# A change to a kernel

A Trainium2 kernel in Tile. Each change is traced through the code before it is run; then its result is given, and at the end why.

## The inputs

From the reference program:

~~~python
D_MODEL = 1024
BATCH = 1
SEQ = 256
DEPTH = 2
DEC_BATCH = 1
DEC_SEQ = 64
PAST_LEN = 256
CHUNK = 64
HEAD_DIM = 64
A_HEADS = D_MODEL // (2 * HEAD_DIM)
B_HEADS = D_MODEL // (2 * HEAD_DIM)
A_WIDTH = A_HEADS * HEAD_DIM
B_WIDTH = B_HEADS * HEAD_DIM
MIX_WIDTH = A_WIDTH + B_WIDTH
A_PAST_CHUNKS = 8
A_PAST = A_PAST_CHUNKS * CHUNK
A_BAND = A_PAST + CHUNK
REL_CLIP = 128
N_REL = 2 * REL_CLIP + 1
IDX_HEADS = 8
IDX_DIM = 64
TOPK_MAX = 256
Q_BLOCK = CHUNK
ROPE_THETA = 10000.0
D_FF = 4 * D_MODEL
LN_EPS = 1e-5
DN_ALPHA = (2 * DEPTH) ** 0.25
DN_BETA = (8 * DEPTH) ** -0.25
IN_SIZES = (A_WIDTH, A_WIDTH, A_WIDTH, B_WIDTH, B_WIDTH, B_WIDTH, IDX_HEADS * IDX_DIM, IDX_DIM, IDX_HEADS)
IN_WIDTH = 3 * A_WIDTH + 3 * B_WIDTH + IDX_HEADS * IDX_DIM + IDX_DIM + IDX_HEADS
kernel_name = 'hybrid_chunkband_dsa_streaming_encoder_step'
_drawn_inputs = setup_inputs
def setup_inputs(seed: int = 0) -> dict:
    key = jax.random.key(seed)
    ks = jax.random.split(key, 20)
    f32 = jnp.float32
    a_keep = min(A_PAST, PAST_LEN)
    x_prompt = jax.random.normal(ks[0], (BATCH, SEQ, D_MODEL), f32)
    x_sample = jax.random.normal(ks[1], (DEC_BATCH, DEC_SEQ, D_MODEL), f32)
    cache_a_k = jax.random.normal(ks[2], (DEPTH, DEC_BATCH, a_keep, A_HEADS, HEAD_DIM), f32)
    cache_a_v = jax.random.normal(ks[3], (DEPTH, DEC_BATCH, a_keep, A_HEADS, HEAD_DIM), f32) * DN_BETA
    cache_b_k = jax.random.normal(ks[4], (DEPTH, DEC_BATCH, PAST_LEN, B_HEADS, HEAD_DIM), f32)
    cache_b_v = jax.random.normal(ks[5], (DEPTH, DEC_BATCH, PAST_LEN, B_HEADS, HEAD_DIM), f32) * DN_BETA
    cache_b_kidx = jax.random.normal(ks[6], (DEPTH, DEC_BATCH, PAST_LEN, IDX_DIM), f32)
    v_a0 = 2 * A_WIDTH
    v_b0 = 3 * A_WIDTH + 2 * B_WIDTH
    col_scale = jnp.ones((IN_WIDTH,), f32).at[v_a0:v_a0 + A_WIDTH].set(DN_BETA).at[v_b0:v_b0 + B_WIDTH].set(DN_BETA)
    w_in = jax.random.normal(ks[7], (DEPTH, D_MODEL, IN_WIDTH), f32) * D_MODEL ** -0.5 * col_scale
    rel_bias = jax.random.normal(ks[8], (DEPTH, A_HEADS, N_REL), f32) * 0.5
    w_out = jax.random.normal(ks[9], (DEPTH, MIX_WIDTH, D_MODEL), f32) * MIX_WIDTH ** -0.5 * DN_BETA
    ln1_g = 1.0 + 0.05 * jax.random.normal(ks[10], (DEPTH, D_MODEL), f32)
    ln1_b = 0.02 * jax.random.normal(ks[11], (DEPTH, D_MODEL), f32)
    w_up = jax.random.normal(ks[12], (DEPTH, D_MODEL, D_FF), f32) * D_MODEL ** -0.5 * DN_BETA
    w_down = jax.random.normal(ks[13], (DEPTH, D_FF, D_MODEL), f32) * D_FF ** -0.5 * DN_BETA
    ln2_g = 1.0 + 0.05 * jax.random.normal(ks[14], (DEPTH, D_MODEL), f32)
    ln2_b = 0.02 * jax.random.normal(ks[15], (DEPTH, D_MODEL), f32)
    return {'x_prompt': x_prompt, 'x_sample': x_sample,
            'cache_a_k': cache_a_k, 'cache_a_v': cache_a_v,
            'cache_b_k': cache_b_k, 'cache_b_v': cache_b_v, 'cache_b_kidx': cache_b_kidx,
            'w_in': w_in, 'rel_bias': rel_bias, 'w_out': w_out,
            'ln1_g': ln1_g, 'ln1_b': ln1_b, 'w_up': w_up, 'w_down': w_down,
            'ln2_g': ln2_g, 'ln2_b': ln2_b}
def setup_inputs(seed=0):
    import zlib
    import numpy as np
    out = dict(_drawn_inputs(seed))
    spreads = {}
    factors = {'cache_a_k': 4.623, 'cache_a_v': 3.633, 'rel_bias': 4.458}
    for name, (base, spread) in spreads.items():
        noise = np.random.default_rng([zlib.crc32(name.encode()), seed]).standard_normal(out[name].shape)
        drawn = base * np.exp(spread * noise) if base else spread * noise
        out[name] = __import__('jax').numpy.asarray(drawn.astype(out[name].dtype))
    for name, factor in factors.items():
        out[name] = (out[name] * factor).astype(out[name].dtype)
    return out
~~~

## The kernel

This version passes the check below.

~~~python
from contextlib import ExitStack
from functools import partial
import numpy as np
import concourse.bass as bass
import concourse.tile as tile
from concourse import mybir
from concourse._compat import with_exitstack
from concourse.masks import make_identity
F32 = mybir.dt.float32
F32R = mybir.dt.float32r
AF = mybir.ActivationFunctionType
ALU = mybir.AluOpType
P = 128
DEPTH = 2
D = 1024
KD = D // P
TP = 256
TS = 64
T = TP + TS
TX = T + 2
HD = 64
NPAIR = 4
NKEY = 320
PAST = 256
DFF = 4096
NF = DFF // P
ALPHA = (2 * DEPTH) ** 0.25
EPS = 1e-5
WI_SCALE = float(np.float32((8 * 64) ** -0.5))
NEG = -1.0e30
TAKEN = -3.0e38
BARRED = -1.0e38
N_UNIT = 67
N_FIRST = 3
FIRST_W = 72 + 2 * P
N_DIST = 447
AHEAD = 4
N_DEFER = 7
N_OUTER = 2
N_SIDE = 4
N_WARM = 6
N_TAIL = 4
STORE = 10.0
TOKENS = slice(0, P), slice(P, 2 * P), slice(T - P, T)
WAIT = [{"lo": 3.4, "rope": 4.6, "scores": 3.4, "peaks": 0.0, "exps": 1.0, "normalise": 5.6, "turn": 3.0,
         "output": 2.0, "finish": 4.0, "value": 5.2, "keys": 6.0, "dots": 10.8, "clip": 0.0, "weigh": 0.2,
         "pick": 4.0, "a": 5.8, "measure": 6.6, "hidden": 4.4, "na": 3, "nb": 1, "pa": 0, "pb": 1, "turn_a": 8.2,
         "apply": 2.6, "renew": 6.2, "renew2": 1.2},
        {"lo": 3.4, "rope": 6.6, "scores": 5.6, "peaks": 0.0, "exps": 2.6, "normalise": 4.2, "turn": 25.8,
         "output": 3.8, "finish": 3.2, "value": 9.2, "keys": 3.0, "dots": 2.8, "clip": 0.0, "weigh": 2.8,
         "pick": 2.2, "a": 0.0, "measure": 3.2, "hidden": 4.0, "na": 2, "nb": 0, "pa": 0, "pb": 0, "turn_a": 5.0,
         "apply": 2.2, "renew": 8.6, "renew2": 1.2}]
IN_NAMES = ["ki0 qi0 qi3 qi2 qi1 qa0 qa1 va2 ka0 va1 ka1 va3 va0 ka3 qa3 ka2 qa2 qb0 kb0 qb3 kb3 qb1 kb1 kb2 qb2 "
            "vb2 vb3 vb1 vb0",
            "va1 va3 va2 va0 qa1 ka1 ka0 qa0 ki0 qi2 qi1 qi0 kb3 qi3 kb1 qa2 ka2 ka3 qa3 kb0 qb2 kb2 qb1 qb0 qb3 "
            "vb1 vb2 vb3 vb0"]
W_IN_ORDER = [[(n[:2], int(n[2])) for n in names.split()] for names in IN_NAMES]
W_IN_AT = {"qa": 0, "ka": 512, "va": 1024, "qb": 1536, "kb": 2048, "vb": 2560, "qi": 3072}
KI_AT = 3584
N_IN = len(W_IN_ORDER[0])
LAYER_UNITS = N_IN + 8 + 32 + 32
OUT_K_ORDER = list(range(8))
NEXT = 3 * 0.136
TURNED = np.concatenate([np.arange(h + 16 * b, h + 16 * b + 16) for b in range(2) for h in (0, HD // 2)])
PARTNER = [p ^ 16 for p in range(32)]
HALVES = [(h, slice(64 * h, 64 * h + 64)) for h in range(2)]
@with_exitstack
def encoder_step(ctx: ExitStack, tc: tile.TileContext, a: dict):
    nc = tc.nc
    ctx.enter_context(tc.manual_schedule())
    const = ctx.enter_context(tc.tile_pool(name="const", bufs=1))
    sb = ctx.enter_context(tc.tile_pool(name="sb", bufs=1))
    ps = ctx.enter_context(tc.tile_pool(name="ps", bufs=1, space=bass.MemoryType.PSUM))
    def ct(shape, name, dt=F32):
        return const.tile(shape, dt, name=name, tag=name)
    uid = [0]
    def st(shape, tag, bufs, dt=F32):
        uid[0] += 1
        return sb.tile(shape, dt, name=f"{tag}_{uid[0]}", tag=tag, bufs=bufs)
    def acc(tag, bufs):
        uid[0] += 1
        return ps.tile([P, 512], F32, name=f"{tag}_{uid[0]}", tag=tag, bufs=bufs)
    def main_acc():
        return acc("mm", 8 - N_SIDE)
    held = [0]
    def side_banks(n, fn, *args):
        if held[0] + n > N_SIDE:
            later(NEXT, fn, *args)
            return None
        held[0] += n
        return [acc("at", N_SIDE) for _ in range(n)]
    def release(n):
        held[0] -= n
    def unit(dt=F32, w=T):
        return st([P, 3 * P], "u", N_UNIT, dt)[:, :w]
    def temp(tag, bufs):
        return st([P, T], tag, bufs)
    clock = [0.0]
    agenda = []
    def later(dt, fn, *args):
        agenda.append((clock[0] + dt, len(agenda), fn, args))
    def advance(dt):
        clock[0] += dt
        while agenda:
            i = min(range(len(agenda)), key=lambda i: agenda[i][0])
            if agenda[i][0] > clock[0]:
                break
            _, _, fn, args = agenda.pop(i)
            fn(*args)
    def put(out, t):
        later(STORE, nc.sync.dma_start, out, t)
    def flush():
        while agenda:
            advance(NEXT)
    units = []
    for i in range(DEPTH):
        at_ki = W_IN_ORDER[i].index(("ki", 0))
        units += [(i, None if s == at_ki else s - (s > at_ki)) for s in range(LAYER_UNITS)]
    raw = {}
    split = {}
    at = {"raw": 0, "split": 0}
    def load_raw(i):
        l, c = units[i]
        if c is None:
            t = st([P, 2, KD, P], "raw", 3)
            nc.sync.dma_start(t[:, 0, :, :72], a["w_ki"][l])
            raw[i] = t[:, 0, :, :72]
        elif c % 2 == 0:
            t = st([P, 2, KD, P], "raw", 3)
            if i == N_FIRST:
                for n in range(2):
                    nc.sync.dma_start(t[:, n], a["w_all"][l, c // 2, :, n])
            else:
                nc.sync.dma_start(t, a["w_all"][l, c // 2])
            raw[i] = t[:, 0]
            raw[i + 1] = t[:, 1]
    def need_raw(upto):
        while at["raw"] <= min(upto, len(units) - 1):
            load_raw(at["raw"])
            at["raw"] += 1
    def prefetch(upto):
        while at["split"] <= min(upto, len(units) - 1):
            i = at["split"]
            while i not in raw:
                advance(NEXT)
            w = raw.pop(i)
            n = w.shape[2]
            hi = st([P, KD, P], "wh", 5, F32R)[:, :, :n]
            lo = st([P, KD, P], "wl", 5, F32R)[:, :, :n]
            nc.scalar.activation(hi, w, AF.Copy)
            split[i] = (hi, lo)
            at["split"] += 1
            later(WAIT[l]["lo"], split_rest, i, hi, lo, w)
    def split_rest(i, hi, lo, w):
        nc.vector.tensor_tensor(lo, w, hi.bitcast(F32), op=ALU.subtract)
        whole.add(i)
        if units[i][1] is None or units[i][1] % 2:
            need_raw(i + 3)
    def until(ready):
        while not ready():
            advance(NEXT)
    def mm3(out, i, k, xh, xl, first, last):
        until(lambda: i in whole)
        hi, lo = split[i]
        nc.tensor.matmul(out, hi[:, k], xh, start=first, stop=False)
        nc.tensor.matmul(out, hi[:, k], xl, start=False, stop=False)
        nc.tensor.matmul(out, lo[:, k], xh, start=False, stop=last)
        advance(NEXT)
    x = ct([P, KD, T], "x")
    ident = ct([P, P], "ident")
    mean_w = ct([P, P], "mean_w")
    eps = ct([P, 1], "eps")
    rope = ct([P, 4, T], "rope")
    ln = ct([P, DEPTH, 4, KD], "ln")
    nc.gpsimd.memset(mean_w, -1.0 / D)
    xs = [(unit(F32R), unit(F32R)) for _ in range(KD)]
    fw = [unit(w=FIRST_W) for _ in range(KD)]
    fh, fl = st([P, KD, FIRST_W], "rh", 1, F32R), st([P, KD, FIRST_W], "rl", 1, F32R)
    for i, (c0, c1) in enumerate(((0, 72), (72, 72 + P), (72 + P, FIRST_W))):
        split[i] = fh[:, :, c0:c1], fl[:, :, c0:c1]
    at["raw"], at["split"] = N_FIRST, N_FIRST
    whole = set(range(N_FIRST))
    cuts = [slice(0, 1), slice(1, 2)] + [slice(k, k + 2) for k in range(2, KD, 2)]
    for k in range(2):
        nc.scalar.dma_start(fw[k], a["w_first"][:, k])
    for g in cuts:
        nc.sync.dma_start(x[:, g], a["xT"][:, g])
        for k in range(max(g.start, 2), g.stop):
            nc.sync.dma_start(fw[k], a["w_first"][:, k])
    need_raw(3)
    nc.sync.dma_start(rope, a["rope"])
    need_raw(5)
    nc.sync.dma_start(ln, a["ln"])
    make_identity(nc, ident)
    nc.gpsimd.memset(eps, EPS)
    warm = main_acc()
    for _ in range(N_WARM):
        nc.tensor.matmul(warm[:, :P], mean_w, mean_w, start=True, stop=True)
    for k in range(KD):
        nc.scalar.activation(xs[k][0], x[:, k], AF.Copy)
        if k == 0:
            nc.vector.tensor_copy(fh[:, k], fw[k])
        else:
            nc.scalar.activation(fh[:, k], fw[k], AF.Copy)
        nc.vector.tensor_tensor(xs[k][1], x[:, k], xs[k][0].bitcast(F32), op=ALU.subtract)
        nc.vector.tensor_tensor(fl[:, k], fw[k], fh[:, k].bitcast(F32), op=ALU.subtract)
    fresh = set(range(KD))
    rh, rl = [st([P, KD, FIRST_W], t, 1, F32R)[:, :, :TX] for t in ("rh", "rl")]
    stats = []
    def project(i, defer, *uses):
        prefetch(i + len(uses) - 1 + AHEAD)
        accs = []
        for n in range(len(uses)):
            accs.append(main_acc()[:split[i + n][0].shape[2]])
        for k in range(KD):
            until(lambda: k in (norm.ready if defer else fresh))
            if i == 0:
                for part, of in ((0, 0), (0, 1), (1, 0)):
                    for n, p in enumerate(accs):
                        nc.tensor.matmul(p[:, :T], split[n][part][:, k], xs[k][of], start=k == 0 and part + of == 0,
                                         stop=k == KD - 1 and part == 1)
                advance(N_FIRST * NEXT)
                continue
            for n, p in enumerate(accs):
                if defer:
                    mm3(p[:, :TX], i + n, k, rh[:, k], rl[:, k], k == 0, k == KD - 1)
                else:
                    mm3(p[:, :T], i + n, k, *xs[k], k == 0, k == KD - 1)
        def settle(p, use):
            if not stats:
                later(NEXT, settle, p, use)
                return
            n = p.shape[0]
            mu, rstd = stats
            c, u = st([P, 1], "c", 6)[:n], temp("z", 3)[:n]
            nc.vector.scalar_tensor_tensor(u, mu[:n], p[:, T:T + 1], p[:, :T], op0=ALU.mult, op1=ALU.add)
            nc.vector.tensor_copy(c, p[:, T + 1:TX])
            nc.vector.tensor_tensor(u, u, rstd[:n], op=ALU.mult)
            later(NEXT, use, (u, c))
        for p, use in zip(accs, uses):
            if defer:
                settle(p, use)
            else:
                use((p[:, :T], None))
    def evacuate(dst, src, scale=1.0):
        s, b = src
        if b is None:
            nc.scalar.activation(dst, s, AF.Copy, scale=scale)
        elif scale != 1.0:
            nc.vector.tensor_scalar(dst, s, b, scale, op0=ALU.add, op1=ALU.mult)
        else:
            nc.scalar.activation(dst, s, AF.Identity, bias=b, scale=scale)
    def rotate(t, f, c):
        sw = unit()
        nc.vector.stream_shuffle(sw, f, PARTNER)
        nc.vector.tensor_tensor(t, f, rope[:, c], op=ALU.mult)
        nc.vector.tensor_tensor(sw, sw, rope[:, c + 1], op=ALU.mult)
        nc.vector.tensor_tensor(t, t, sw, op=ALU.add)
    def roped(t, src, c, out, then):
        f = unit()
        evacuate(f, src)
        def turn():
            rotate(t, f, c)
            if out is not None:
                put(out, t)
            then()
        later(WAIT[l]["rope"], turn)
    def value(v, src, out, then):
        f = unit()
        evacuate(f, src)
        put(out, f)
        def turn():
            got = side_banks(1, turn)
            if not got:
                return
            pt = got[0]
            release(1)
            for c, n in ((0, P), (1, P), (2, TS)):
                nc.tensor.transpose(pt[:n, c * P:(c + 1) * P], f[:, c * P:c * P + n], ident)
            nc.scalar.activation(v[:, 0:2], pt[:, 0:2 * P].rearrange("p (c d) -> p c d", c=2), AF.Copy)
            nc.scalar.activation(v[:TS, 2], pt[:TS, 2 * P:3 * P], AF.Copy)
            then()
        later(WAIT[l]["value"], turn)
    def bias_tiles(l, j):
        e = a["rel"]
        bp, bs = [unit(w=3 * P) for _ in range(2)], unit()
        for h in range(2):
            off = e.offset + (l * 8 + 2 * j + h) * N_DIST
            for dst, at0, n, m in ((bp[h][:, 0:P], 192, P, P), (bp[h][:, P:], 64, P, 2 * P),
                                   (bs[64 * h:64 * h + 64], 0, TS, NKEY)):
                nc.gpsimd.dma_start(dst, bass.AP(tensor=e.tensor, offset=off + at0, ap=[[1, n], [1, m]]))
        return bp, bs
    def sample_blocks(f, at, keep):
        other = f[:, (at + 64 if keep == 0 else at - 64):][:, :64]
        here = f[:, at:at + 64]
        mine, rest = HALVES[keep][1], HALVES[1 - keep][1]
        nc.gpsimd.tensor_copy(other[rest], here[rest])
        nc.gpsimd.memset(here[rest], 0.0)
        nc.gpsimd.memset(other[mine], 0.0)
    class Pair:
        def __init__(self, l, br, j, add):
            self.qf, self.k, self.v = unit(w=3 * P), unit(), unit(w=3 * P).rearrange("p (c d) -> p c d", c=3)
            self.o = unit(F32R), unit(F32R)
            self.flip = br == "a"
            self.q = self.qf[:, 64:] if self.flip else self.qf[:, :T]
            self.qs = self.qf[:, :P] if self.flip else self.qf[:, 2 * P:]
            nc.gpsimd.memset(self.v[TS:, 2], 0.0)
            self.add = add
            self.kc, self.vc = unit(w=PAST), unit(w=PAST).rearrange("p (c d) -> p c d", c=2)
            nc.gpsimd.dma_start(self.kc, a["kc" + br][l, j])
            nc.gpsimd.dma_start(self.vc, a["vc" + br][l, j])
            self.cols = (slice(192, T), slice(64, 192), slice(0, 64)) if self.flip else (
                slice(0, P), slice(P, 2 * P), slice(TP, T))
            self.have = set()
            self.done = False
        def got(self, what):
            self.have.add(what)
            if what == "q":
                sample_blocks(self.qf, 64 if self.flip else 2 * P, 1 if self.flip else 0)
            if what in "qk" and {"q", "k"} <= self.have:
                later(WAIT[l]["scores"], self.scores)
            if {"v", "p"} <= self.have:
                later(WAIT[l]["output"], self.output)
        def scores(self):
            if not self.add:
                later(NEXT, self.scores)
                return
            q, k = self.q, self.k
            t0, t1, ts = self.cols
            banks = side_banks(3, self.scores)
            if not banks:
                return
            for t, c0, c1 in ((t0, 0, P), (t1, P, 3 * P)):
                for h, r in HALVES:
                    nc.tensor.matmul(banks[h][:, c0:c1], q[r, t], k[r, 0:c1 - c0], start=True, stop=True)
            for keys, c0, c1 in ((self.kc, 0, PAST), (k[:, TP:T], PAST, NKEY)):
                nc.tensor.matmul(banks[2][:, c0:c1], self.qs, keys, start=True, stop=True)
            if self.flip:
                for b in self.add[0]:
                    nc.gpsimd.memset(b[64:P, 64:P], NEG)
                    nc.gpsimd.memset(b[64:P, 5 * 64:6 * 64], NEG)
            later(WAIT[l]["peaks"], self.peaks, banks)
        def peaks(self, banks):
            add_p, add_s = self.add
            self.sp = [unit(w=3 * P) for _ in range(2)]
            self.ss = unit()
            self.mx, self.sums = st([P, 5], "mx", 3), st([P, 5], "sums", 3)
            self.parts = []
            for h in range(2):
                for c0, c1 in ((0, P), (P, 3 * P)):
                    self.parts.append((self.sp[h][:, c0:c1], banks[h][:, c0:c1], add_p[h][:, c0:c1]))
            self.parts.append((self.ss, banks[2][:, :NKEY], add_s))
            for i, (dst, s, add) in enumerate(self.parts):
                nc.vector.tensor_tensor_reduce(dst, s, add, scale=1.0, scalar=-3.0e38, op0=ALU.add, op1=ALU.max,
                                               accum_out=self.mx[:, i:i + 1])
            release(3)
            nc.vector.tensor_scalar(self.mx, self.mx, -1.0, None, op0=ALU.mult)
            later(WAIT[l]["exps"], self.exps)
        def exps(self):
            for i, (p, _, _) in enumerate(self.parts):
                nc.scalar.activation(p, p, AF.Exp, bias=self.mx[:, i:i + 1], scale=1.0,
                                     accum_out=self.sums[:, i:i + 1])
            later(WAIT[l]["normalise"], self.normalise)
        def normalise(self):
            nc.vector.reciprocal(self.sums, self.sums)
            for i, (p, _, _) in enumerate(self.parts):
                if i < WAIT[l]["na" if self.flip else "nb"]:
                    nc.scalar.activation(p, p, AF.Copy, scale=self.sums[:, i:i + 1])
                else:
                    nc.vector.tensor_scalar(p, p, self.sums[:, i:i + 1], None, op0=ALU.mult)
            later(WAIT[l]["turn_a" if self.flip else "turn"], self.turn)
        def turn(self):
            banks = side_banks(3, self.turn)
            if not banks:
                return
            release(3)
            self.pt = []
            for h, (p, t) in enumerate(zip((*self.sp, self.ss), banks)):
                pt = unit(w=3 * P)
                if h == 2:
                    nc.gpsimd.memset(pt[TS:, 2 * P:], 0.0)
                for c, n in ((0, P), (1, P), (2, P if h < 2 else TS)):
                    nc.tensor.transpose(t[:n, c * P:(c + 1) * P], p[:, c * P:c * P + n], ident)
                if h < WAIT[l]["pa" if self.flip else "pb"]:
                    nc.vector.tensor_copy(pt, t[:, :3 * P])
                elif h < 2:
                    nc.scalar.activation(pt, t[:, :3 * P], AF.Copy)
                else:
                    nc.scalar.activation(pt[:, :2 * P], t[:, :2 * P], AF.Copy)
                    nc.scalar.activation(pt[:TS, 2 * P:], t[:TS, 2 * P:3 * P], AF.Copy)
                self.pt.append(pt)
            self.got("p")
        def output(self):
            t0, t1, ts = self.cols
            got = side_banks(1, self.output)
            if not got:
                return
            v, vc, pt, p = self.v, self.vc, self.pt, got[0]
            for t, c, n, first, last in ((t0, 0, 0, True, True), (t1, 0, 1, True, False), (t1, 1, 2, False, True)):
                for h, r in HALVES:
                    nc.tensor.matmul(p[r, t], v[:, c, r], pt[h][:, n * P:(n + 1) * P], start=first, stop=last)
            for c, vals in enumerate((vc[:, 0], vc[:, 1], v[:, 2])):
                for h, r in HALVES:
                    nc.tensor.matmul(p[r, ts], vals[:, r], pt[2][:, c * P + 64 * h:c * P + 64 * h + 64],
                                     start=c == 0, stop=c == 2)
            later(WAIT[l]["finish"], self.finish, p)
        def finish(self, p):
            pv = p[:, T - 1::-1] if self.flip else p[:, :T]
            nc.scalar.activation(self.o[0], pv, AF.Copy)
            nc.vector.tensor_tensor(self.o[1], pv, self.o[0].bitcast(F32), op=ALU.subtract)
            release(1)
            self.done = True
    class Index:
        def __init__(self, l):
            self.l = l
            self.qf = [unit(w=3 * P) for _ in range(4)]
            self.q = [q[:, :T] for q in self.qf]
            self.kx = unit(w=PAST)
            nc.gpsimd.dma_start(self.kx, a["kidx"][l])
            self.mask = []
            self.k = self.w = None
            self.weighed = 0
        def keys(self, src):
            self.kw, self.kd = unit(), unit()
            evacuate(self.kw[:72], src)
            for h in range(2):
                nc.scalar.activation(self.kd[64 * h:64 * h + 64], self.kw[0:64], AF.Copy)
            later(WAIT[l]["keys"], self.turn)
        def turn(self):
            self.k = unit()
            rotate(self.k, self.kd, 0)
            put(a["o_ki"][self.l], self.k[0:64])
            self.weights()
        def weights(self):
            got = side_banks(1, self.weights)
            if not got:
                return
            release(1)
            kw, pw = self.kw, got[0]
            i8 = ident[64:72, 64:72]
            for c in range(2):
                nc.tensor.matmul(pw[:, 8 * c:8 * c + 8], kw[64:72, c * P:(c + 1) * P], i8, start=True, stop=True)
            for h, r in HALVES:
                nc.tensor.matmul(pw[r, 16:20], kw[64:72, TP:T], i8[:, h::2], start=True, stop=True)
            self.w = st([P, 20], "wi", 1)
            nc.vector.tensor_scalar(self.w, pw[:, 0:20], WI_SCALE, None, op0=ALU.mult)
            self.sp, self.ss = unit(w=3 * P), unit()
            self.cuts = ((self.sp, 0, P), (self.sp, P, 3 * P), (self.ss, 0, NKEY))
        def got(self, j):
            sample_blocks(self.qf[j], 2 * P, 0)
            later(WAIT[l]["dots"], self.dots, j)
        def dots(self, j):
            if self.k is None:
                later(NEXT, self.dots, j)
                return
            q, k = self.q[j], self.k
            banks = side_banks(3, self.dots, j)
            if not banks:
                return
            for c0, c1, t in ((0, P, slice(0, P)), (P, 3 * P, slice(P, 2 * P))):
                for h, r in HALVES:
                    nc.tensor.matmul(banks[h][:, c0:c1], q[r, t], k[r, 0:c1 - c0], start=True, stop=True)
            for keys, c0, c1 in ((self.kx, 0, PAST), (k[:, TP:T], PAST, NKEY)):
                nc.tensor.matmul(banks[2][:, c0:c1], self.qf[j][:, 2 * P:], keys, start=True, stop=True)
            later(WAIT[l]["clip"], self.clip, j, banks)
        def clip(self, j, banks):
            parts = [unit(w=3 * P), unit(w=3 * P), unit()]
            for r, p in zip(parts, banks):
                nc.scalar.activation(r, p[:, :r.shape[1]], AF.Relu)
            release(3)
            later(WAIT[l]["weigh"], self.weigh, j, parts)
        def weigh(self, j, parts):
            if self.w is None:
                later(NEXT, self.weigh, j, parts)
                return
            for h in range(2):
                for i in range(3 if h == 0 else 2):
                    sc, c0, c1 = self.cuts[i]
                    n = 8 * i + (j if i == 2 else 2 * j + h)
                    w, r = self.w[:, n:n + 1], parts[2 if i == 2 else h][:, c0:c1]
                    if self.weighed == 0 and h == 0:
                        nc.vector.tensor_scalar(sc[:, c0:c1], r, w, None, op0=ALU.mult)
                    else:
                        nc.vector.scalar_tensor_tensor(sc[:, c0:c1], r, w, sc[:, c0:c1], op0=ALU.mult, op1=ALU.add)
            self.weighed += 1
            if self.weighed == 4:
                nc.vector.memset(self.sp[0:64, 64:P], BARRED)
                nc.vector.memset(self.sp[0:64, 5 * 64:6 * 64], BARRED)
                other = unit()
                for h, r in HALVES:
                    nc.scalar.activation(other[r], self.ss[64 - 64 * h:128 - 64 * h], AF.Copy)
                later(NEXT, self.fold, other)
        def fold(self, other):
            nc.vector.tensor_tensor(self.ss, self.ss, other, op=ALU.add)
            self.pick(0)
        def pick(self, n):
            now = [c for c, rounds in zip(self.cuts, (8, 8, 10)) if n < rounds]
            tops = [st([P, 8], "m8", 4) for _ in now]
            for m8, (sc, c0, c1) in zip(tops, now):
                nc.vector.max(m8, sc[:, c0:c1])
            for m8, (sc, c0, c1) in zip(tops, now):
                nc.vector.match_replace(out=sc[:, c0:c1], in_to_replace=m8, in_values=sc[:, c0:c1], imm_value=TAKEN)
            if n < 9:
                later(WAIT[l]["pick"], self.pick, n + 1)
                return
            for sc in (self.sp, self.ss):
                nc.vector.tensor_scalar(sc, sc, -2.0e38, NEG, op0=ALU.is_gt, op1=ALU.mult)
            self.mask += [(self.sp, self.sp), self.ss]
    class Norm:
        def __init__(self, l, which, ahead):
            self.g, self.b = ln[:, l, 2 * which], ln[:, l, 2 * which + 1]
            self.ahead = ahead
            self.s1, self.s2 = temp("s1", 1), temp("s2", 1)
            self.left = KD
            self.ready = set()
            self.done = set()
            if ahead:
                gb = ln[:, l, 2 * which:2 * which + 2].rearrange("p a k -> p k a")
                nc.scalar.activation(rh[:, :, T:TX], gb, AF.Copy)
                nc.vector.tensor_tensor(rl[:, :, T:TX], gb, rh[:, :, T:TX].bitcast(F32), op=ALU.subtract)
        def add(self, m, psum):
            r = x[:, m]
            nc.vector.scalar_tensor_tensor(r, r, ALPHA, psum, op0=ALU.mult, op1=ALU.add)
            if self.ahead:
                nc.scalar.activation(rh[:, m, :T], r, AF.Copy, scale=self.g[:, m:m + 1])
            sq = self.s2 if self.left == KD and m == 0 else temp("sq", 2)
            nc.scalar.activation(sq, r, AF.Square)
            later(NEXT, self.sum, m, sq)
        def sum(self, m, sq):
            r = x[:, m]
            if self.ahead:
                nc.vector.scalar_tensor_tensor(rl[:, m, :T], r, self.g[:, m:m + 1], rh[:, m, :T].bitcast(F32),
                                               op0=ALU.mult, op1=ALU.subtract)
            self.ready.add(m)
            if self.left == KD:
                nc.vector.tensor_copy(self.s1, r)
            else:
                nc.vector.tensor_tensor(self.s1, self.s1, r, op=ALU.add)
                nc.vector.tensor_tensor(self.s2, self.s2, sq, op=ALU.add)
            self.left -= 1
            if self.ahead and not self.left:
                later(WAIT[l]["measure"], self.measure)
        def measure(self):
            got = side_banks(2, self.measure)
            if not got:
                return
            release(2)
            pm, pe = got
            nc.tensor.matmul(pm[:, :T], mean_w, self.s1, start=True, stop=True)
            nc.tensor.matmul(pe[:, :T], mean_w, self.s2, start=True, stop=True)
            self.mu, self.rstd = temp("mu", 1), temp("rstd", 1)
            nc.scalar.activation(self.rstd, pm[:, :T], AF.Square)
            nc.scalar.activation(self.mu, pm[:, :T], AF.Copy)
            nc.vector.tensor_tensor(self.rstd, pe[:, :T], self.rstd, op=ALU.add)
            nc.scalar.activation(self.rstd, self.rstd, AF.Sqrt, bias=eps, scale=-1.0)
            nc.vector.reciprocal(self.rstd, self.rstd)
            stats[:] = [self.mu, self.rstd]
        def apply(self, k, to=None):
            r = x[:, k:k + 2]
            for s, op in ((self.mu, ALU.add), (self.rstd, ALU.mult)):
                nc.vector.tensor_tensor(r, r, s[:, None].to_broadcast([P, 2, T]), op=op)
            later(WAIT[l]["apply"], self.scale, k, to)
        def scale(self, k0, to):
            for k in (k0, k0 + 1):
                g, b = self.g[:, k:k + 1], self.b[:, k:k + 1]
                nc.scalar.activation(x[:, k], x[:, k], AF.Identity, bias=b, scale=g)
                self.done.add(k)
            if to is not None:
                for k in (k0, k0 + 1):
                    nc.scalar.activation(to[k][0], x[:, k], AF.Copy)
                later(WAIT[l]["apply"], self.rest, k0, to)
        def rest(self, k0, to):
            for k in (k0, k0 + 1):
                nc.vector.tensor_tensor(to[k][1], x[:, k], to[k][0].bitcast(F32), op=ALU.subtract)
                fresh.add(k)
    class LastNorm(Norm):
        def __init__(self, l, which):
            super().__init__(l, which, False)
            self.rg = st([P, KD, FIRST_W], "rh", 1)[:, :, :T]
            self.g_row = st([P, KD, FIRST_W], "rl", 1)[0:1, 0:4].rearrange("p k t -> p (k t)")[:, :D]
            nc.sync.dma_start(self.g_row, a["g_last"])
            self.ones = unit(w=P)
            nc.gpsimd.memset(self.ones, 1.0)
        def add(self, m, psum):
            if m < KD - 1:
                super().add(m, psum)
            else:
                self.finish(psum)
        def sum(self, m, sq):
            super().sum(m, sq)
            nc.scalar.activation(self.rg[:, m], x[:, m], AF.Copy, scale=self.g[:, m:m + 1])
        def finish(self, psum):
            m, g, b, rg = KD - 1, self.g, self.b, self.rg
            r, sq = x[:, m], temp("sq", 2)
            on_pe = range(N_TAIL)
            pc, pm, pr = side_banks(3, None)
            banks = {}
            def centre(k, part):
                if part == 0:
                    banks[k] = main_acc()[:, :T]
                    nc.tensor.matmul(banks[k], ident, rg[:, k], start=True, stop=False)
                else:
                    nc.tensor.matmul(banks[k], self.g_row[:, k * P:(k + 1) * P], mu, start=False, stop=True)
            def gather(c0, part, first=False, last=False):
                for i, t in enumerate(TOKENS):
                    nc.tensor.matmul(pc[:, c0 + i:c0 + i + 1], part[:, t], mean_w[:, 0:1], start=first and i == 0,
                                     stop=last and i == 2)
            gather(3, self.s2, first=True)
            centre(0, 0)
            nc.vector.scalar_tensor_tensor(r, r, ALPHA, psum, op0=ALU.mult, op1=ALU.add)
            nc.scalar.activation(sq, r, AF.Square)
            nc.vector.tensor_tensor(self.s1, self.s1, r, op=ALU.add)
            gather(0, self.s1)
            gather(3, sq, last=True)
            nc.tensor.matmul(pm[:, :T], mean_w, self.s1, start=True, stop=True)
            mu, w, v = temp("mu", 1)[0:1], st([P, 3], "mx", 3), st([P, 3], "sums", 3)
            nc.scalar.activation(w, pc[:, 0:3], AF.Square)
            nc.scalar.activation(rg[:, m], r, AF.Copy, scale=g[:, m:m + 1])
            nc.vector.tensor_tensor(v, pc[:, 3:6], w, op=ALU.add)
            nc.scalar.activation(v, v, AF.Sqrt, bias=eps, scale=-1.0)
            nc.scalar.activation(mu, pm[0:1, :T], AF.Copy)
            off_pe = [k for k in range(KD) if k not in on_pe]
            def take_mean(k):
                nc.vector.scalar_tensor_tensor(rg[:, k], pm[:, :T], g[:, k:k + 1], rg[:, k], op0=ALU.mult, op1=ALU.add)
            nc.vector.reciprocal(v, v)
            d = temp("rstd", 1)
            nc.vector.tensor_tensor(d[:, :2 * P].rearrange("p (c d) -> p c d", c=2),
                                    ident[:, None].to_broadcast([P, 2, P]),
                                    v[:, 0:2, None].to_broadcast([P, 2, P]), op=ALU.mult)
            nc.scalar.activation(d[:, 2 * P:T], ident[:, 64:P], AF.Copy, scale=v[:, 2:3])
            for k in off_pe:
                take_mean(k)
            centre(1, 0)
            nc.tensor.matmul(pr[:, :T], self.ones, d, start=True, stop=True)
            centre(0, 1)
            centre(1, 1)
            for k in on_pe[2:]:
                centre(k, 0)
                centre(k, 1)
            rstd = temp("sq", 2)
            nc.scalar.activation(rstd, pr[:, :T], AF.Copy)
            for k in off_pe + list(on_pe):
                pair = (banks[k], rstd) if k in banks else (rg[:, k], pr[:, :T])
                nc.vector.tensor_tensor(x[:, k], *pair, op=ALU.mult)
                nc.scalar.activation(x[:, k], x[:, k], AF.Identity, bias=b[:, k:k + 1])
                nc.sync.dma_start(a["o_y"][:, k], x[:, k])
            release(3)
    norm = None
    for l in range(DEPTH):
        base = l * LAYER_UNITS
        index = Index(l)
        pairs = {}
        def take(name, j, src):
            if name == "ki":
                index.keys(src)
            elif name == "qi":
                roped(index.q[j], src, 0, None, lambda: index.got(j))
            else:
                p, kind, br = pairs[name[1], j], name[0], name[1]
                if kind == "v":
                    value(p.v, src, a["o_" + name][l, j], lambda: p.got("v"))
                elif br == "b":
                    roped(getattr(p, kind), src, 2 if kind == "q" else 0, a["o_kb"][l, j] if kind == "k" else None,
                          lambda: p.got(kind))
                elif kind == "q":
                    evacuate(p.q, (src[0][:, T - 1::-1], src[1]), scale=HD ** -0.5)
                    later(WAIT[l]["a"] - WAIT[l]["scores"] if kind == "k" else 0, p.got, kind)
                else:
                    evacuate(p.k, src)
                    put(a["o_ka"][l, j], p.k)
                    later(WAIT[l]["a"] - WAIT[l]["scores"] if kind == "k" else 0, p.got, kind)
        uses = []
        for s, (name, j) in enumerate(W_IN_ORDER[l]):
            br = name[1]
            if name[1] in "ab" and (br, j) not in pairs:
                pairs[br, j] = Pair(l, br, j, bias_tiles(l, j) if br == "a" else index.mask)
            uses.append(partial(take, name, j))
            if l > 0 or s > N_FIRST - 2:
                project(base + s + 1 - len(uses), l > 0 and s < N_DEFER, *uses)
                uses = []
        wo = base + N_IN
        stats.clear()
        norm = Norm(l, 0, True)
        prefetch(wo + AHEAD)
        accs = [main_acc() for _ in range(N_OUTER)]
        order = [pairs["ab"[k // 4], k % 4] for k in OUT_K_ORDER]
        for i, k in enumerate(OUT_K_ORDER):
            until(lambda: order[i].done)
            for m in range(N_OUTER):
                mm3(accs[m][:, :T], wo + m, k, *order[i].o, i == 0, i == KD - 1)
        for m in range(KD):
            if m < N_OUTER:
                p = accs[m]
            else:
                prefetch(wo + m + AHEAD)
                p = main_acc()
                for i, k in enumerate(OUT_K_ORDER):
                    mm3(p[:, :T], wo + m, k, *order[i].o, i == 0, i == KD - 1)
            norm.add(m, p[:, :T])
        hid = {}
        def hidden(f, src):
            u, b = src
            hh, hl = unit(F32R), unit(F32R)
            nc.scalar.activation(u, u, AF.Relu, bias=b)
            nc.scalar.activation(hh, u, AF.Square)
            later(WAIT[l]["hidden"], hidden_rest, f, u, hh, hl)
        def hidden_rest(f, u, hh, hl):
            h = temp("h", 2)
            nc.vector.tensor_tensor(h, u, u, op=ALU.mult)
            nc.vector.tensor_tensor(hl, h, hh.bitcast(F32), op=ALU.subtract)
            hid[f] = hh, hl
        project(wo + KD, True, partial(hidden, 0), partial(hidden, 1))
        for f in range(2, NF):
            project(wo + KD + f, True, partial(hidden, f))
        wd = wo + KD + NF
        final = l == DEPTH - 1
        before = norm
        for m in range(KD):
            if m % 2 == 0:
                later(2.0, before.apply, m)
            p = main_acc()
            for c in range(4):
                prefetch(wd + 4 * m + c + AHEAD)
                for k in range(KD):
                    until(lambda: KD * c + k in hid)
                    mm3(p[:, :T], wd + 4 * m + c, k, *hid[KD * c + k], c + k == 0, c == 3 and k == KD - 1)
            if m == 0:
                norm = LastNorm(l, 1) if final else Norm(l, 1, True)
                stats.clear()
            until(lambda: m in before.done)
            norm.add(m, p[:, :T])
        if not final:
            fresh.clear()
            xs = [(unit(F32R), unit(F32R)) for _ in range(KD)]
            def renew(k, norm=norm, to=xs):
                if stats:
                    norm.apply(k, to)
                else:
                    later(NEXT, renew, k)
            for k in range(0, KD, 2):
                later(WAIT[l]["renew"] + WAIT[l]["renew2"] * k, renew, k)
    flush()
def rope_tables():
    half = HD // 2
    inv = np.float32(10000.0) ** (-np.arange(half, dtype=np.float32) / np.float32(half))
    ang = np.arange(T, dtype=np.float32)[None, :] * inv.astype(np.float32)[:, None]
    c, s = np.cos(ang).astype(np.float32), np.sin(ang).astype(np.float32)
    cos = np.concatenate([c, c, c, c], 0)
    sin = np.concatenate([-s, s, -s, s], 0)
    scale = np.float32(HD ** -0.5)
    rows = np.concatenate([TURNED, HD + TURNED])
    return np.ascontiguousarray(np.stack([cos, sin, cos * scale, sin * scale], 1)[rows])
def lay_out(i):
    c = np.ascontiguousarray
    xt = np.concatenate([i["x_prompt"][0], i["x_sample"][0]], 0)
    out = {"xT": c(xt.T.reshape(KD, P, T).transpose(1, 0, 2)), "rope": rope_tables()}
    w = i["w_in"].reshape(DEPTH, KD, P, -1)
    order = np.arange(w.shape[-1])
    for at, n in ((W_IN_AT["qb"], 8), (W_IN_AT["kb"], 8), (W_IN_AT["qi"], 8), (KI_AT, 1)):
        order[at:at + n * HD] = (at + HD * np.arange(n)[:, None] + TURNED).ravel()
    w = w[..., order]
    out["w_ki"] = c(w[:, :, :, KI_AT:KI_AT + 72].transpose(0, 2, 1, 3))
    def blocks(w, starts):
        b = np.stack([w[:, :, :, s:s + P] for s in starts], 1)
        return b.transpose(0, 1, 3, 2, 4)
    starts = [[W_IN_AT[n] + P * j for n, j in order if n != "ki"] for order in W_IN_ORDER]
    parts = [np.concatenate([blocks(w[l:l + 1], starts[l]) for l in range(DEPTH)])]
    parts.append(blocks(i["w_out"].reshape(DEPTH, KD, P, D), range(0, D, P)))
    parts.append(blocks(i["w_up"].reshape(DEPTH, KD, P, DFF), range(0, DFF, P)))
    wd = i["w_down"].reshape(DEPTH, 4, KD, P, KD, P).transpose(0, 4, 1, 3, 2, 5)
    parts.append(wd.reshape(DEPTH, 32, P, KD, P))
    wa = np.concatenate(parts, 1)
    out["w_all"] = c(wa.reshape(DEPTH, 50, 2, P, KD, P).transpose(0, 1, 3, 2, 4, 5))
    out["w_first"] = c(np.concatenate([out["w_ki"][0], out["w_all"][0, 0, :, 0], out["w_all"][0, 0, :, 1]], 2))
    for br in "ab":
        k = i[f"cache_{br}_k"][:, 0]
        if br == "b":
            k = k[..., TURNED]
        out["kc" + br] = c(k.reshape(DEPTH, PAST, NPAIR, P).transpose(0, 2, 3, 1))
        v = i[f"cache_{br}_v"][:, 0]
        out["vc" + br] = c(v.reshape(DEPTH, 2, P, NPAIR, P).transpose(0, 3, 2, 1, 4))
    ki = i["cache_b_kidx"][:, 0][..., TURNED].transpose(0, 2, 1)
    out["kidx"] = c(np.concatenate([ki, ki], 1))
    r = i["rel_bias"]
    out["rel"] = c(np.concatenate([np.repeat(r[:, :, 256:], N_DIST - 256, 2), r[:, :, :0:-1]], 2))
    lns = np.stack([i["ln1_g"], i["ln1_b"], i["ln2_g"], i["ln2_b"]], 1)
    out["g_last"] = c(i["ln2_g"][DEPTH - 1:])
    out["ln"] = c(lns.reshape(DEPTH, 4, KD, P).transpose(3, 0, 1, 2))
    return out
_OUTS = {
    "o_y": (P, KD, T),
    "o_ka": (DEPTH, NPAIR, P, T), "o_va": (DEPTH, NPAIR, P, T),
    "o_kb": (DEPTH, NPAIR, P, T), "o_vb": (DEPTH, NPAIR, P, T),
    "o_ki": (DEPTH, HD, T),
}
def kernel(**inputs):
    import concourse.bacc as bacc
    from concourse.bass_utils import run_bass_kernel_spmd
    arrays = lay_out({k: np.asarray(v) for k, v in inputs.items()})
    nc = bacc.Bacc("TRN2", target_bir_lowering=False, num_devices=1, dynamic_dma_scratch_size=4096)
    aps = {}
    for name, v in arrays.items():
        aps[name] = nc.dram_tensor(name, v.shape, mybir.dt.from_np(v.dtype), kind="ExternalInput").ap()
    for name, shape in _OUTS.items():
        aps[name] = nc.dram_tensor(name, shape, F32, kind="ExternalOutput").ap()
    with tile.TileContext(nc) as tc:
        encoder_step(tc, aps)
    r = run_bass_kernel_spmd(nc, [arrays], core_ids=[0]).results[0]
    c = np.ascontiguousarray
    y = np.asarray(r["o_y"]).transpose(1, 0, 2).reshape(D, T).T
    out = [c(y[None, :TP]), c(y[None, TP:])]
    heads = {}
    for n in ("ka", "va", "kb", "vb"):
        heads[n] = np.asarray(r["o_" + n]).reshape(DEPTH, 8, HD, T).transpose(0, 3, 1, 2)[:, None]
    heads["ki"] = np.asarray(r["o_ki"]).transpose(0, 2, 1)[:, None]
    back = np.argsort(TURNED)
    for n in ("kb", "ki"):
        heads[n] = heads[n][..., back]
    order = ("ka", "va", "kb", "vb", "ki")
    return tuple(out + [c(heads[n][:, :, :TP]) for n in order] + [c(heads[n][:, :, TP:]) for n in order])
~~~

## The check

Each version is built for the chip and then run in the instruction-level simulator with its race detector on. The run must end, and the outputs must be finite and agree with the reference within bounds. A version can fail by a data race, a semaphore race, a deadlock, NaN or inf, wrong values, a read of memory that it has not written, or a refusal by the build. The simulator fills memory that was never written with NaN and refuses most reads of bytes that still belong to an earlier tile. Tile gives a tile its slot at its first write; tiles of one tag take their slots in the order in which the code first writes them, while other ready work may be reordered; a deadlock over slots is found when the kernel is built. The race detector takes semaphore waits and drains, with what follows from them, as order. Queue order serves between TensorE's matmuls and transposes, except in the row-tile case below; on another engine it does not order a compute instruction's write after an earlier compute instruction's read, whatever the distance. It also counts as data races, when nothing orders them, two engines on one PSUM bank and 32-partition quadrant, reads included; two matmuls from different row tiles of one tiling mode into one bank and quadrant; and two Pool instructions in which different Q7 cores both read or both write the same 16 partitions, the cores being counted from each operand's start partition. A wait on an engine's compute instruction covers its earlier compute instructions. Most reads of SBUF or PSUM bytes last written under another tensor's name are refused, padding included.

## Change 1, to the kernel above

~~~diff
--- before.py
+++ after.py
@@ -39,7 +39,8 @@
 N_OUTER = 2
 N_SIDE = 4
 N_WARM = 6
-N_TAIL = 4
+N_TAIL = 2
+BY_POOL = 3, 5, 7
 STORE = 10.0
 TOKENS = slice(0, P), slice(P, 2 * P), slice(T - P, T)
 WAIT = [{"lo": 3.4, "rope": 4.6, "scores": 3.4, "peaks": 0.0, "exps": 1.0, "normalise": 5.6, "turn": 3.0,
@@ -579,8 +580,6 @@
             self.rg = st([P, KD, FIRST_W], "rh", 1)[:, :, :T]
             self.g_row = st([P, KD, FIRST_W], "rl", 1)[0:1, 0:4].rearrange("p k t -> p (k t)")[:, :D]
             nc.sync.dma_start(self.g_row, a["g_last"])
-            self.ones = unit(w=P)
-            nc.gpsimd.memset(self.ones, 1.0)
         def add(self, m, psum):
             if m < KD - 1:
                 super().add(m, psum)
@@ -616,32 +615,29 @@
             mu, w, v = temp("mu", 1)[0:1], st([P, 3], "mx", 3), st([P, 3], "sums", 3)
             nc.scalar.activation(w, pc[:, 0:3], AF.Square)
             nc.scalar.activation(rg[:, m], r, AF.Copy, scale=g[:, m:m + 1])
-            nc.vector.tensor_tensor(v, pc[:, 3:6], w, op=ALU.add)
-            nc.scalar.activation(v, v, AF.Sqrt, bias=eps, scale=-1.0)
+            nc.vector.scalar_tensor_tensor(v, pc[:, 3:6], -1.0, w, op0=ALU.mult, op1=ALU.subtract)
+            nc.gpsimd.tensor_scalar(v, v, EPS, -0.5, op0=ALU.add, op1=ALU.pow)
             nc.scalar.activation(mu, pm[0:1, :T], AF.Copy)
             off_pe = [k for k in range(KD) if k not in on_pe]
-            def take_mean(k):
+            for i, t in enumerate(TOKENS):
+                lo = 64 if i == 2 else 0
+                nc.tensor.matmul(pr[:, t.start + lo:t.stop], v[:, i:i + 1].to_broadcast([P, P]), ident[:, lo:],
+                                 start=i == 0, stop=i == 2)
+            rstd = temp("sq", 2)
+            nc.scalar.activation(rstd, pr[:, :T], AF.Copy)
+            for k in off_pe:
                 nc.vector.scalar_tensor_tensor(rg[:, k], pm[:, :T], g[:, k:k + 1], rg[:, k], op0=ALU.mult, op1=ALU.add)
-            nc.vector.reciprocal(v, v)
-            d = temp("rstd", 1)
-            nc.vector.tensor_tensor(d[:, :2 * P].rearrange("p (c d) -> p c d", c=2),
-                                    ident[:, None].to_broadcast([P, 2, P]),
-                                    v[:, 0:2, None].to_broadcast([P, 2, P]), op=ALU.mult)
-            nc.scalar.activation(d[:, 2 * P:T], ident[:, 64:P], AF.Copy, scale=v[:, 2:3])
-            for k in off_pe:
-                take_mean(k)
             centre(1, 0)
-            nc.tensor.matmul(pr[:, :T], self.ones, d, start=True, stop=True)
             centre(0, 1)
             centre(1, 1)
             for k in on_pe[2:]:
                 centre(k, 0)
                 centre(k, 1)
-            rstd = temp("sq", 2)
-            nc.scalar.activation(rstd, pr[:, :T], AF.Copy)
             for k in off_pe + list(on_pe):
-                pair = (banks[k], rstd) if k in banks else (rg[:, k], pr[:, :T])
-                nc.vector.tensor_tensor(x[:, k], *pair, op=ALU.mult)
+                if k in banks:
+                    nc.vector.tensor_tensor(x[:, k], banks[k], rstd, op=ALU.mult)
+                else:
+                    (nc.gpsimd if k in BY_POOL else nc.vector).tensor_tensor(x[:, k], rg[:, k], rstd, op=ALU.mult)
                 nc.scalar.activation(x[:, k], x[:, k], AF.Identity, bias=b[:, k:k + 1])
                 nc.sync.dma_start(a["o_y"][:, k], x[:, k])
             release(3)
~~~

### Trace

1. The hunks, in order.
 - Constants: `N_TAIL` goes from 4 to 2, and `BY_POOL = 3, 5, 7` is new. This touches the "mm" PSUM tag and the split of the eight blocks.
 - `LastNorm.__init__`: `self.ones`, a "u" unit, and its Pool memset are removed.
 - `finish`, statistics: `v` becomes `-pc - w` on VectorE, then `(v + EPS) ** -0.5` on Pool. The ScalarE Sqrt, the VectorE reciprocal and `d` (tag "rstd") are removed.
 - `finish`, broadcast: three matmuls into bank `pr` replace one. Their stationary operand is `v[:, i:i + 1].to_broadcast([P, P])` and their moving operand is `ident`. `rstd` (tag "sq") is copied from `pr` earlier.
 - `finish`, final products: off-PE blocks read `rstd` in SBUF instead of `pr`, and blocks 3, 5 and 7 run on Pool.

2. Block split. `on_pe = range(N_TAIL)` gives 0 and 1, so `off_pe` is 2, 3, 4, 5, 6, 7. The calls are `centre(0, 0)`, `centre(1, 0)`, `centre(0, 1)`, `centre(1, 1)`; `on_pe[2:]` is empty. `banks` ends with keys 0 and 1, which is exactly what `if k in banks` selects. Does every off-PE block have its mean taken? The loop `for k in off_pe` covers 2 to 7, so the newly moved 2 and 3 are included. `rg[:, 2]` was written in `LastNorm.sum` by the scaled copy, and `rg[:, 7]` by `nc.scalar.activation(rg[:, m], r, AF.Copy, scale=g[:, m:m + 1])`, which stands before the loop. "mm" has 8 - 4 = 4 slots. One holds the last `psum` until the VectorE add and two serve `centre`, so fewer are needed than before.

3. Sign of the variance. `mean_w` is -1/1024. Columns 3:6 of `pc` sum `s2` and `sq` against it, giving -E[x²]; columns 0:3 give -E[x], and `w` is its square. The new line computes `(pc * -1.0) - w` = E[x²] - E[x]², the variance with a positive sign. The old code had its negative and used `scale=-1.0`. Adding `EPS` and raising to -0.5 gives the reciprocal deviation, so both removed operations are accounted for. The base is a variance plus 1e-5 over rows with real spread, so NaN from a negative base is not to be expected.

4. Legality of these two. The VectorE instruction has one PSUM tensor, `pc`, and one SBUF tensor, `w`. The Trainium skill's PSUM page forbids only a second tensor input from PSUM. Its output is fp32 in SBUF. The Pool instruction reads and writes `v` in SBUF with two immediates, so the ban on Pool touching PSUM is not met. Does Pool accept `ALU.pow`? The Trainium skill does not say; the printed lines name the enum member but show no other use of it. This stays a residual risk of refusal, with no line pointing to one.

5. Ordering of `v`. VectorE writes it, Pool reads and rewrites it, then PE reads it three times. All accesses are through one tile, so Tile supplies the semaphores between engines. `v` is [P, 3], and all 128 partitions of all three columns are written because each `part[:, t]` in `gather` has 128 columns. No unwritten entry can enter the contraction. The "sums" and "mx" tags keep three slots, as before.

6. Broadcast matmuls. With lhsT[k, m] = v[k, i] for every m, the output at [m, n] is the sum over k of v[k, i] · ident[k, lo + n] = v[lo + n, i].
 - i = 0: `t` = 0:128, `lo` = 0, output columns 0:128, moving `ident[:, 0:]`, 128 wide.
 - i = 1: columns 128:256, 128 wide.
 - i = 2: `t` = 192:320, `lo` = 64, output columns 256:320, moving `ident[:, 64:]`, 64 wide. Column 2 of `v` holds tokens 192 to 319, so row 64 + n is token 256 + n, which is output column 256 + n.

 Together they write 0:320 once each, and every output partition carries the same row. Shapes agree. The stationary operand has 128 columns at step 0 over one fp32 per partition, with its partitions on dim 0, as the SBUF rule asks. Both operands are fp32 and start at partition 0.

7. Accumulation bits in `pr`. Flags are start True, False, False. Does a False start add to stale data? The first matmul clears the bits over the whole 2 KiB bank on all four quadrants and then sets only columns 0:128. By the Trainium skill's PSUM page, a matmul without the first flag overwrites where the bit is clear; columns 128:320 are clear at that time. No other matmul writes this bank in between, because `pr` is a separate "at" slot from `pc` and `pm`, and `centre` uses "mm". All three use the full 128-row array, so row tiles do not differ. The values are right.

8. `rstd = temp("sq", 2)`. The two earlier holders are block 6's `sq` and the `sq` of `finish`. Block 6's is read in `sum`, set for `later(NEXT)`, and block 7's 32 × 8 calls of `mm3` each advance the clock by `NEXT`, so that read is issued long before. The new tile takes that slot; its reader (VectorE) is finished through Tile's release. The `sq` of `finish` is the other slot and is read by `gather(3, sq, last=True)`, already issued. Moving the allocation earlier makes no cycle: the copy waits on `pr`, which waits on `v`, which waits on `pc`, all issued before it. ACT next needs only the final products, and `mu` precedes the copy. PE reaching `centre(1, 0)` waits for `v` from Pool, and Pool waits on nothing later in PE's queue.

9. PSUM engines. `pr` is now written by PE and read by ACT only, where before VectorE read it too. `pm` is read by ACT for `mu` and by VectorE for the means. Those are same-bank reads by two engines, and Tile serialises a same-bank pair within a tensor. `pc` is read by ACT and then by VectorE, which also needs `w`, so the order is by data as well.

10. Pool products. For k = 3, 5, 7 inputs `rg[:, k]` and `rstd` and output `x[:, k]` are all SBUF fp32, start partition 0, 320 elements. `rg[:, k]` was last written by VectorE's mean step, `rstd` by ACT. `x[:, 7]` was read earlier by ACT (Square, scaled copy) and VectorE (the `s1` sum), and `x[:, 3]` and `x[:, 5]` by earlier sums; Tile tracks these as write-after-read across engines. ACT then rewrites `x[:, k]` and the DMA follows. Core k serves the same 16 partitions of every operand, so no two Q7 cores share partitions. The three instructions do not depend on each other.

11. Removed pieces. `self.ones` is read nowhere else in the printed code, and no unit is allocated after it, so the "u" rotation only loses its last member. `d` was the last user of "rstd"; `before.rstd` is read only in `apply`, unaffected. `eps` is still used by `Norm.measure`. `release(3)` still pairs with `side_banks(3, None)`.

12. Weighing. Arithmetic, token mapping, bits, slots and orderings close. The riskiest new accesses are the Pool `pow`, whose legality rests on no printed rule, and the step-0 stationary operand. The line `nc.tensor.matmul(pr[:, t.start + lo:t.stop], ...)` with `start=i == 0` closes the value question. No fault is found; a refusal by the build is the main remaining doubt, and a pass is the forecast.

Verdict before the run: it passes the check (chance of passing: 84 in 100).

### Result

The version was refused by the build.

~~~text
AssertionError: tensor_scalar on nc.gpsimd: op0=add and op1=pow must each be one of bypass, add, subtract, mult, max, min, is_equal, is_gt, is_ge, is_le, is_lt, the Pool engine's TENSOR_SCALAR op set (neuron-cc: NCC_IXCG966 "Instruction engine check failed (Pool)"; a bit-vector op pair is a Vector-engine-only form there, NCC_IBIR766). not_equal and the bit-vector ops run on nc.vector.tensor_scalar; divide, pow, mod and abs_max on neither engine's tensor_scalar
  line 803, in kernel: encoder_step(tc, aps)
  line 727, in encoder_step: norm.add(m, p[:, :T])
  line 587, in add: self.finish(psum)
  line 619, in finish: nc.gpsimd.tensor_scalar(v, v, EPS, -0.5, op0=ALU.add, op1=ALU.pow)
~~~

## Trying a fix

Step 4 of the trace raised whether Pool accepts `ALU.pow` but left it open. The message settles it: `op0=add` belongs to Pool's listed set, while `op1=pow` does not, and `pow` runs on neither engine's `tensor_scalar`. The change set this off with `nc.gpsimd.tensor_scalar(v, v, EPS, -0.5, op0=ALU.add, op1=ALU.pow)`, so moving that line to VectorE would not cure it. A repair has to supply the reciprocal root of `v` plus `EPS` by supported instructions. ScalarE's `Sqrt` with `bias=eps`, then `nc.vector.reciprocal`, does so, as in `Norm.measure`. Since `v` is now E[x²] - E[x]², already positive, the scale must be 1.0, not the old -1.0. No other printed line uses `pow`; the other new Pool instructions are `tensor_tensor` with `ALU.mult`.

~~~diff
--- before.py
+++ after.py
@@ -617,5 +617,6 @@
             nc.scalar.activation(rg[:, m], r, AF.Copy, scale=g[:, m:m + 1])
             nc.vector.scalar_tensor_tensor(v, pc[:, 3:6], -1.0, w, op0=ALU.mult, op1=ALU.subtract)
-            nc.gpsimd.tensor_scalar(v, v, EPS, -0.5, op0=ALU.add, op1=ALU.pow)
+            nc.scalar.activation(v, v, AF.Sqrt, bias=eps, scale=1.0)
+            nc.vector.reciprocal(v, v)
             nc.scalar.activation(mu, pm[0:1, :T], AF.Copy)
             off_pe = [k for k in range(KD) if k not in on_pe]
~~~

Both replacement instructions have the forms that `Norm.measure` uses, and `v` keeps its three columns, so the same reciprocal deviation reaches the broadcast matmuls. Tile orders VectorE, ScalarE, VectorE and PE through that tile, and none waits on later work. No slot is added. What remains is what the refusal hid: the stationary operand of step 0, the split writes into `pr`, and the Pool products. The `start=False` writes into fresh columns have a precedent in `gather`, so a pass is likely. Chance of passing: 88 in 100.

The patched version passed the check.

The run confirms that the refusal is gone and that the split broadcast and the Pool products pass together; no run tested either alone, and the patched version was not run on a chip. The patch cures the fault for the check. It gives up the Pool step for `v`, putting Sqrt back on ScalarE and the reciprocal on VectorE. Mending the preceding line too, with the earlier negative variance and `scale=-1.0`, should also serve.

## Why change 1 failed

The deciding rule comes from the message: both ops of a Pool `tensor_scalar` must belong to the listed set. It is applied while `finish` is traced for the last block, so no schedule, slot or value plays a part. Before the change these lines were protected because ScalarE took the root and VectorE the reciprocal, and no Pool arithmetic stood there.

On a chip. The build refuses this version, so no program exists and nothing reaches a chip.

The trace in hindsight. Step 4 went wrong. It asked "Does Pool accept `ALU.pow`?" and left it as "a residual risk of refusal, with no line pointing to one". The right operation was named, yet step 12 forecast a pass. The printed code held a warning: every other `tensor_scalar` uses mult, add or `is_gt`, `pow` appears nowhere else, and the kernel before the change takes this root with a ScalarE Sqrt and a VectorE reciprocal. Someone who knows the op set that the message lists could refuse the line on sight.

Step 8's count does not hold: block 7 makes 4 × 8 = 32 calls of `mm3`, not "32 × 8". Since `sum` is due after one `NEXT`, the conclusion stands. Step 11's "`before.rstd` is read only in `apply`" is false: `settle` reads the same tile through `stats`. Those reads are issued before `finish`, so nothing followed from it.

To carry over. When a change moves arithmetic to a Pool `tensor_scalar`, check both ops against the set that the message lists; `pow` is outside it, and by the message it is on neither engine's `tensor_scalar`.
